# A change to a kernel

A Trainium2 kernel in raw Bass. Each change is traced through the code before it is run; then its result is given, and at the end why.

## The inputs

From the reference program:

~~~python
D_MODEL = 1024
BATCH = 1
SEQ = 512
DEPTH = 2
DEC_BATCH = 8
DEC_SEQ = 1
PAST_LEN = 2048
PAGE_SIZE = 128
PLE_DIM = 256
N_MIXERS = 2
N_A = (DEPTH + 1) // 2
N_B = DEPTH // 2
EPS = 1e-6
ML_HEADS = 4
ML_DV = D_MODEL // ML_HEADS
ML_DK = ML_DV // 2
ML_CHUNK = 64
ML_HK = ML_HEADS * ML_DK
ML_IN = 2 * ML_HK + 2 * D_MODEL + 2 * ML_HEADS
FORGET_BIAS = 3.0
SW_HEADS = 16
SW_KV_HEADS = 4
SW_HD = D_MODEL // SW_HEADS
SW_GROUP = SW_HEADS // SW_KV_HEADS
WINDOW = 128
SW_BLOCK = WINDOW
SW_IN = (SW_HEADS + 2 * SW_KV_HEADS) * SW_HD
ROPE_THETA = 10000.0
D_FF = 2816
CONV_W = 3
kernel_name = "hybrid_mlstm_swa_convffn_decode_step"
_drawn_inputs = setup_inputs
def setup_inputs(seed: int = 0) -> dict:
    key = jax.random.key(seed)
    ks = iter(jax.random.split(key, 32))
    def nrm(shape, scale=1.0):
        return jax.random.normal(next(ks), shape, jnp.float32) * scale
    nbuf = min(WINDOW, PAST_LEN)
    D = D_MODEL
    return {
        "x_prompt": nrm((BATCH, SEQ, D)),
        "x_sample": nrm((DEC_BATCH, DEC_SEQ, D)),
        "p_prompt": nrm((DEPTH, BATCH, SEQ, PLE_DIM)),
        "p_sample": nrm((DEPTH, DEC_BATCH, DEC_SEQ, PLE_DIM)),
        "state_mlstm_C": nrm((N_A, DEC_BATCH, ML_HEADS, ML_DK, ML_DV)),
        "state_mlstm_n": nrm((N_A, DEC_BATCH, ML_HEADS, ML_DK)),
        "state_mlstm_m": nrm((N_A, DEC_BATCH, ML_HEADS)),
        "cache_swa_k": nrm((N_B, DEC_BATCH, nbuf, SW_KV_HEADS, SW_HD)),
        "cache_swa_v": nrm((N_B, DEC_BATCH, nbuf, SW_KV_HEADS, SW_HD)),
        "state_conv": nrm((DEPTH, DEC_BATCH, CONV_W - 1, 2 * D_FF)),
        "g_pre_mix": 1.0 + nrm((DEPTH, D), 0.02),
        "g_post_mix": 1.0 + nrm((DEPTH, D), 0.02),
        "g_pre_ffn": 1.0 + nrm((DEPTH, D), 0.02),
        "g_post_ffn": 1.0 + nrm((DEPTH, D), 0.02),
        "g_ple": 1.0 + nrm((DEPTH, D), 0.02),
        "ml_w_in": nrm((N_A, D, ML_IN), D ** -0.5),
        "ml_b_gate": nrm((N_A, 2 * ML_HEADS), 0.1) + jnp.repeat(jnp.array([0.0, FORGET_BIAS], jnp.float32), ML_HEADS),
        "ml_w_out": nrm((N_A, D, D), D ** -0.5),
        "sw_w_in": nrm((N_B, D, SW_IN), D ** -0.5),
        "sw_sinks": nrm((N_B, SW_HEADS), 0.5),
        "sw_w_out": nrm((N_B, SW_HEADS * SW_HD, D), (SW_HEADS * SW_HD) ** -0.5),
        "ffn_w_up": nrm((DEPTH, D, 2 * D_FF), D ** -0.5),
        "ffn_conv_w": nrm((DEPTH, CONV_W, 2 * D_FF), CONV_W ** -0.5),
        "ffn_conv_b": nrm((DEPTH, 2 * D_FF), 0.02),
        "ffn_w_down": nrm((DEPTH, D_FF, D), D_FF ** -0.5),
        "ple_w_proj": nrm((DEPTH, PLE_DIM, D), PLE_DIM ** -0.5),
        "ple_w_gate": nrm((DEPTH, D, D), D ** -0.5),
    }
def setup_inputs(seed=0):
    import zlib
    import numpy as np
    out = dict(_drawn_inputs(seed))
    spreads = {}
    factors = {'g_post_ffn': 3.377, 'g_ple': 200.0, 'sw_sinks': 8.0}
    for name, (base, spread) in spreads.items():
        noise = np.random.default_rng([zlib.crc32(name.encode()), seed]).standard_normal(out[name].shape)
        drawn = base * np.exp(spread * noise) if base else spread * noise
        out[name] = __import__('jax').numpy.asarray(drawn.astype(out[name].dtype))
    for name, factor in factors.items():
        out[name] = (out[name] * factor).astype(out[name].dtype)
    return out
~~~

## The kernel

This version passes the check below. Parts that the changes do not touch are left out, as marked.

~~~python
from contextlib import ExitStack
import concourse.bass as bass
from concourse import mybir
F32 = mybir.dt.float32
F32R = mybir.dt.float32r
BF16 = mybir.dt.bfloat16
ALU = mybir.AluOpType
ACT = mybir.ActivationFunctionType
AXX = mybir.AxisListType.X
P = 128
D = 1024
KT = D // P
SEQ, DEC = 512, 8
T = SEQ + DEC
HT = T // 2
NL = 2
# ... lines 17 to 19 left out
NB = SEQ // P
HD = 64
NKV, NG = 4, 4
NQ = NKV * NG
QK_SCALE = float(HD) ** -0.5
PAST, WINDOW, THETA = 2048, 128, 10000.0
FT = 22
UP = 2 * FT
# ... lines 28 to 31 left out
NEG = -1.0e30
# ... lines 33 to 88 left out
G_PRE_MIX, G_POST_MIX, G_PRE_FFN, G_POST_FFN, G_PLE = range(5)
C_IDENT, C_ONES, C_CAUSAL, C_BAND = 0, P, 2 * P, 3 * P
# ... lines 91 to 96 left out
class Chain:
    def __init__(self, eng, sem):
        self.eng, self.sem, self.n = eng, sem, 0
    def did(self, ins):
        ins.then_inc(self.sem, 1)
        self.n += 1
    def link(self, ins):
        self.did(ins)
        self.eng.wait_ge(self.sem, self.n)
def build(nc, g):
    with ExitStack() as ctx:
        def at(name, shape, offset, dt=F32):
# ... lines 109 to 134 left out
        def weight_slot(i, region):
            wH.append(region(f"wH{i}", [P, blocks[i] * P], F32R))
            where = region.top
# ... lines 138 to 142 left out
        cg = sb("cg", [P, T])
        cv = sb("cv", [P, T])
# ... lines 145 to 147 left out
        rstd = sb("rstd", [P, T])
# ... lines 149 to 156 left out
        sst = sb("sst", [P, 8])
        ident = const[:, C_IDENT:C_IDENT + P]
# ... lines 159 to 224 left out
        sw = Region(low_at)
        vs = sw("vs", [P, 2, T])
        vst = sw("vst", [P, NB, NKV * HD])
        assert sw.top <= arena
# ... lines 229 to 243 stand in the diff
        vc = at("vc", [P, DEC, NKV * HD], vc_at)
        cos_t = sw("cos_t", [P, T])
        sin_t = sw("sin_t", [P, T])
        qpad = sw("qpad", [P, DEC * (2 * P + NQ)])
        vnew = sw("vnew", [DEC, NKV * HD])
# ... lines 249 to 255 stand in the diff
        spT = u[:, 1, 2:2 + 2 * P]
        tile = [psum(f"tile{k}", [P, 2, 512]) for k in range(2)]
        sums = psum("sums", [P, 2, 512])
        side = psum("side", [P, 2, 512])
# ... lines 260 to 266 left out
        s_mm, s_read = sem("chunk_done"), sem("tile_read")
# ... lines 268 to 285 left out
        s_turn, s_trd, s_tra, s_tsr = sem("turned"), sem("turn_read_dve"), sem("turn_read_act"), sem("turn_samples")
# ... lines 287 to 296 left out
        s_swc, s_qz, s_rot, s_rotr, s_swk, s_rope = (sem("window_in"), sem("qpad_zero"), sem("rotated"),
                                                    sem("rot_read"), sem("consts_rounded"), sem("rope_done"))
        s_vt, s_vtr, s_qp, s_sps, s_sz, s_se = (sem("v_turned"), sem("v_turn_read"), sem("qpad_ready"),
# ... lines 300 to 302 left out
        s_z, s_soft, s_norm, s_tu, s_tua, s_tud, s_pv, s_or = (
# ... lines 304 to 315 left out
        def halves(ap):
            return ap.rearrange("p (q t) -> p q t", q=2)
        def bank(stage, c):
            if stage[:2] == "up":
                return side if c == 2 else tile[c % 2 if c < SPLIT else (c + 1) % 2]
            if stage[:4] == "down":
                return tile[(c + 1) % 2]
            if stage[:3] == "ple":
                return side if c == 2 else tile[(c + 1) % 2 if c < SPLIT else c % 2]
            if stage == "kv":
                return side if c == 2 else tile[c % 2 if c < SPLIT else (c + 1) % 2]
            return tile[c % 2]
        def square(stage, q, k):
            if stage[:2] == "up":
                return squares_up[int(stage[2])][:, KT * q + k, :]
            if q == 0 and k < KT // 2:
                return sg[k // 2][:, tokens(k % 2)]
# ... lines 333 to 342 stand in the diff
        @block.sync
        def _(sp):
            sp.dma_start(h[:, 0:2, :], g.x[:, 0:2, :]).then_inc(s_x, 16)
            sp.dma_start(raw[0][:, 0:KT // 2 * P], g.weights["kv"][0, :, 0:KT // 2 * P]).then_inc(s_raw0, 16)
# ... lines 347 to 381 left out
            for k0, k1 in ((0, 4), (4, 6), (6, 7)):
                sp.wait_ge(s_h, KT + k1)
                sp.dma_start(g.y[:, k0:k1, :], h[:, k0:k1, :]).then_inc(s_ystored, 16)
# ... lines 385 to 391 left out
        def _(pool):
# ... lines 393 to 412 left out
            for n in range(NH):
                pool.dma_start(mspread[n], g.m_rows[n:n + 1, :].to_broadcast([P, SEQ])).then_inc(s_mspread, 16)
# ... lines 415 to 472 left out
        def _(act):
# ... lines 474 to 482 left out
            def root(stage, q, dst):
                act.wait_ge(s_ss, SUM[stage, q])
                nc.scalar.activation(dst[:, tokens(q)], sums[:, q, 0:HT], ACT.Sqrt, bias=eps[:, 0:1],
                                     scale=1.0 / D).then_inc(s_root, 1)
            def pre_root(stage, q):
                act.wait_ge(s_squ, KT + PREROOT[stage, q])
                nc.scalar.activation(rstd[:, tokens(q)], sums[:, q, 0:HT], ACT.Sqrt, bias=eps[:, 0:1],
                                     scale=1.0 / (32 * D)).then_inc(s_rootp, 1)
# ... lines 491 to 493 left out
            def inputs(stage, k, q, layer, norm):
                act.wait_ge(s_added, ADD0[POST[stage]] + KT * q + k + 1)
                nc.scalar.activation(xH[:, k, tokens(q)], h[:, k, tokens(q)], ACT.Copy,
                                     scale=gains[:, layer, norm, k:k + 1]).then_inc(s_xh, 1)
# ... lines 498 to 521 left out
            for k in range(KT):
# ... lines 523 to 533 left out
                nc.scalar.activation(xH[:, k, :], h[:, k, :], ACT.Copy,
                                     scale=gains[:, 0, G_PRE_MIX, k:k + 1]).then_inc(s_xh, 1)
# ... lines 536 to 539 left out
            nc.scalar.activation(halves(rstd[:]), sums[:, :, 0:HT], ACT.Sqrt, bias=eps[:, 0:1],
                                 scale=1.0 / (32 * D)).then_inc(s_root, 1)
# ... lines 542 to 551 left out
            def decays(n):
# ... lines 553 to 556 left out
                for j in range(NB):
                    bias = acol[:, j, n:n + 1]
                    last = nc.scalar.activation(prob[:, n % 2, at0:at0 + P], cg[:, j * P:j * P + P],
# ... lines 560 to 569 left out
            def numerators(n):
                for i, b in enumerate(reversed(range(NB))):
# ... lines 572 to 574 left out
                    nc.scalar.activation(ytok[:, b, :], num_bank(e)[:, 0:DV], ACT.Copy,
                                         scale=rden[:, (NB * n + i) % (2 * NB):(NB * n + i) % (2 * NB) + 1]
# ... lines 577 to 602 left out
            def feed_forward(layer, mixer, y, beside):
# ... lines 604 to 648 left out
                for c in range(UP):
                    if c > SPLIT:
                        high(*ahead(up, c + 2))
                    r, dst = c % 2, (cg, cv)[c % 2]
# ... lines 653 to 660 left out
                    nc.scalar.activation(dst[:], u[:, r, 2:], ACT.Identity, bias=taps[:, r, 3:4],
                                         scale=taps[:, r, 2:3]).then_inc(s_ca, 1)
# ... lines 663 to 678 left out
                def p_copy(j):
                    for q in range(2):
# ... lines 681 to 684 left out
                        nc.scalar.activation(pwo[:, j, tokens(q)], p_bank(j)[:, q, 0:HT], ACT.Copy).then_inc(s_pwr, 1)
# ... lines 686 to 724 left out
                def sigmoid(c):
                    act.wait_ge(s_read, READ0[ple] + c + 1)
                    nc.scalar.activation(sg[c % 4], sg[c % 4], ACT.Sigmoid).then_inc(s_sig, 1)
                def last_sigmoid():
                    for q in range(2):
                        act.wait_ge(s_read, READ0[ple] + KT + q)
                        nc.scalar.activation(sg[3][:, tokens(q)], sg[3][:, tokens(q)], ACT.Sigmoid).then_inc(s_sig, 1)
                def next_high(c):
                    if layer + 1 < NL:
                        act.wait_ge(s_h, KT * layer + c + 1)
                        nc.scalar.activation(pxH[:, c, :], h[:, c, :], ACT.Copy,
                                             scale=gains[:, layer + 1, G_PRE_MIX, c:c + 1]).then_inc(s_xh, 1)
                        if c >= 2:
                            act.wait_ge(s_acc, ACC0["qkv"] + c)
# ... lines 739 to 756 left out
            act.wait_ge(s_swc, 16 * 5)
            act.wait_ge(s_const_rest, 16)
            nc.scalar.activation(identB[:], ident, ACT.Copy).then_inc(s_swk, 1)
            nc.scalar.activation(bandB[:], band, ACT.Copy).then_inc(s_swk, 1)
            load_sqrt()
            def rotate(t):
                act.wait_ge(s_read, READ0["qkv"] + t + 1)
                if t > 3:
                    act.wait_ge(s_rotr, t - 3)
                half = HD // 2
                for i in range(P // half):
                    last = nc.scalar.activation(rotated[half * i:half * i + half, t % 2, :],
# ... lines 769 to 797 stand in the diff
                act.wait_ge(s_or, 4 * gp + 4)
                for k in (2 * gp, 2 * gp + 1):
                    nc.scalar.activation(xH[:, k, 0:SEQ], att[:, k, 0:SEQ], ACT.Copy).then_inc(s_xh, 1)
# ... lines 801 to 807 stand in the diff
                    act.wait_ge(s_satt, 1)
                    nc.scalar.activation(xH[:, :, SEQ:T], att[:, :, SEQ:T], ACT.Copy).then_inc(s_xh, 1)
            for c in range(COUNT["qkv"]):
                g = c - FIRST
# ... lines 812 to 820 left out
                if c == 0:
                    act.wait_ge(s_ss, SUM["qkv", 0])
                    nc.scalar.activation(halves(rstd[:]), sums[:, :, 0:HT], ACT.Sqrt, bias=eps[:, 0:1],
                                         scale=1.0 / D).then_inc(s_root, 1)
# ... lines 825 to 844 left out
        def _(pe):
# ... lines 846 to 872 left out
            def free_after(stage, k0):
                r = READ0[stage]
                if stage[:2] == "up" or stage[:3] == "ple" or stage == "kv":
                    pe.wait_ge(s_read, r + (k0 - 2 if k0 < SPLIT + 2 else k0 - 1))
                elif r + k0 >= 2:
                    pe.wait_ge(s_read, r + k0 - 1)
# ... lines 879 to 887 left out
            def square_sum(stage, q):
                pe.wait_ge(s_psumr, PREROOT[stage, q])
                nc.tensor.matmul(sums[:, q, 0:HT], ones, square(stage, q, 0), start=True, stop=True).then_inc(s_squ, 1)
# ... lines 891 to 902 left out
            X = (xH, xL)
# ... lines 904 to 957 left out
            def memory_query(b):
                pe.wait_ge(s_cnew, b + 1)
                for n in range(NH):
                    mm = nc.tensor.matmul(sums[32 * n:32 * n + DEC, 0, 0:DV], qmask[:, b % 2, n, :],
                                          cring[:, b % 2, n, :], start=b == 0, stop=b == DEC - 1,
                                          skip_group_check=True)
# ... lines 964 to 1114 left out
            def feed_forward(layer, mixer, beside):
# ... lines 1116 to 1147 left out
                for k0 in range(KT - 1):
                    for part in range(2):
# ... lines 1150 to 1153 left out
                        if part == 0:
                            if k0 < 2:
                                pe.wait_ge(s_read, READ0[up] + UP - 1 + k0)
                            else:
                                pe.wait_ge(s_yr, YREAD0[down] + k0 - 1)
# ... lines 1159 to 1217 left out
            def turn_values():
                pe.wait_ge(s_read, READ0["qkv"] + 2)
                pe.wait_ge(s_side, KT)
                pe.wait_ge(s_root, ROOT["qkv", 0])
                for i in range(2):
                    for b in range(NB):
                        mm = nc.tensor.transpose(side[:, i, b * P:b * P + P], vs[:, i, b * P:b * P + P], ident)
                    mm.then_inc(s_vt, 1)
                for i in range(2):
                    mm = nc.tensor.transpose(sums[0:DEC, 0, i * P:i * P + P], vs[:, i, SEQ:T], ident)
# ... lines 1228 to 1283 stand in the diff
                pe.wait_ge(s_soft, 4 * NB - 1)
                for c in range(c0, c1):
                    mm = nc.tensor.matmul(tile[0][:, 1, 0:WINDOW + 1], qpad[:, c * P:c * P + P], kc[:, c // 2, c % 2, :],
                                          start=(c == 0), stop=(c == 2 * DEC - 1), skip_group_check=True)
                if c1 == 2 * DEC:
                    mm.then_inc(s_sps, 1)
            def sample_turn():
                pe.wait_ge(s_spn, 2)
                nc.tensor.transpose(side[:, 0, 0:P], sp[:, 0:P], ident)
                nc.tensor.matmul(side[:, 0, P:2 * P], ones, spd, start=True, stop=True).then_inc(s_spt, 1)
            def sample_weigh():
                pe.wait_ge(s_sptr, 1)
                for c in range(2 * DEC):
                    b, G = divmod(c, 2)
# ... lines 1298 to 1300 left out
            groups = 4 * NB
            for c in range(COUNT["qkv"]):
# ... lines 1303 to 1311 left out
                if g > 0:
                    pe.wait_ge(s_soft, g)
                chunk("qkv", c, (pxH, pxL), fresh=c == 0, between=attend)
                if c == 0:
                    pe.wait_ge(s_acc, ACC0["qkv"] + KT + 1)
# ... lines 1317 to 1341 left out
        def _(dve):
            chain = Chain(dve, s_dve)
            def low(stage, k):
# ... lines 1345 to 1347 left out
                nc.vector.tensor_tensor(wL[j][:, 0:n], raw[j][:, 0:n], wH[j][:, 0:n].bitcast(F32),
                                        ALU.subtract).then_inc(s_low, 1)
# ... lines 1350 to 1361 left out
            def residual(post, pre, y, layer, g_post, g_pre):
                def step(k, q):
                    n = ADD0[post] + KT * q
                    if k < KT:
                        if n + k >= 2:
                            dve.wait_ge(s_added, n + k - 1)
                        nc.vector.scalar_tensor_tensor(
                            out=update(k), in0=y[:, k, tokens(q)], scalar=gains[:, layer, g_post, k:k + 1],
                            in1=cg[:, tokens(q)], op0=ALU.mult, op1=ALU.mult).then_inc(s_update, 1)
                    if 1 <= k <= KT:
                        dve.wait_ge(s_update, n + k)
                        nc.vector.tensor_tensor(h[:, k - 1, tokens(q)], h[:, k - 1, tokens(q)], update(k - 1), ALU.add
                                                ).then_inc(s_added, 1)
# ... lines 1375 to 1384 stand in the diff
                nc.vector.tensor_tensor(dst[:, tokens(0)], bank(stage, c)[:, 0, 0:HT], rstd[:, tokens(0)], ALU.mult)
            def second_read(stage, c, dst):
                dve.wait_ge(s_mm, CHUNK0[stage] + c + 1)
                nc.vector.tensor_tensor(dst[:, tokens(1)], bank(stage, c)[:, 1, 0:HT], rstd[:, tokens(1)], ALU.mult
                                        ).then_inc(s_read, 1)
                dve.wait_ge(s_read, READ0[stage] + c + 1)
# ... lines 1391 to 1419 left out
            nc.vector.tensor_copy(halves(acc[:]), sums[:, :, 0:HT]).then_inc(s_partr, 1)
# ... lines 1421 to 1464 left out
            def gate_columns():
# ... lines 1466 to 1471 left out
                nc.vector.tensor_tensor(wcol[:], acol[:], rs[:, 0, 0:NH].unsqueeze(1).to_broadcast([P, NB, NH]),
                                        ALU.subtract).then_inc(s_dml, 1)
            def turn_read(i):
# ... lines 1475 to 1478 left out
                if i % 4 == 3:
                    dst = (ktoks, vtoks, vtoks)[i // 4][:].rearrange("b n d -> b (n d)")
# ... lines 1481 to 1504 left out
            def new_memory(b):
# ... lines 1506 to 1514 left out
                for n in range(NH):
                    last = nc.vector.scalar_tensor_tensor(
# ... lines 1517 to 1559 left out
            def gated(n):
                dve.wait_ge(s_numt, n + 1)
                for half in range(2):
                    o = kvq[:, NH + 2 * n + half, 0:SEQ]
                    last = nc.vector.tensor_tensor(o, turned_num(half), o, ALU.mult)
# ... lines 1565 to 1633 left out
            def feed_forward(layer, mixer, y, beside):
# ... lines 1635 to 1684 left out
                def conv(c):
                    r, dst = c % 2, (cg, cv)[c % 2]
# ... lines 1687 to 1714 left out
                for c in range(COUNT[down] - 2):
# ... lines 1716 to 1719 left out
                    if c % 2:
# ... lines 1721 to 1723 left out
                        nc.vector.tensor_tensor(acc[:], acc[:], sq[:, k % 2, :], ALU.add).then_inc(s_acc, 1)
# ... lines 1725 to 1748 left out
                last = layer + 1 == NL
                if not last:
                    clear_acc()
                def embed_square(c):
                    dve.wait_ge(s_psq, c + 1)
                    dve.wait_ge(s_acc, ACC0["qkv"] + c + 1)
                    nc.vector.tensor_tensor(acc[:], acc[:], sq[:, c % 2, :], ALU.add).then_inc(s_acc, 1)
                def gated_sum(c):
# ... lines 1757 to 1760 left out
                    nc.vector.tensor_tensor(cv[:], sg[c % 4], pwo[:, c, :], ALU.mult).then_inc(s_side, 1)
                    dve.wait_ge(s_side, KT * layer + c + 1)
                    nc.vector.tensor_tensor(h[:, c, :], h[:, c, :], cv[:], ALU.add).then_inc(s_h, 1)
                    if not last:
                        if c:
                            embed_square(c - 1)
                        dve.wait_ge(s_xh, XSET["qkv"] + c + 1)
# ... lines 1768 to 1771 left out
                def last_chunk():
                    n, c = KT * (layer + 1), KT - 1
                    dve.wait_ge(s_h, n - 1)
                    for q in range(2):
# ... lines 1776 to 1779 left out
                        nc.vector.tensor_tensor(sg[3][:, tokens(q)], bank(ple, c)[:, q, 0:HT], rstd[:, tokens(q)], ALU.mult
                                                ).then_inc(s_read, 1)
# ... lines 1782 to 1802 left out
                if last:
                    last_chunk()
                else:
                    gate_read(7)
                    gated_sum(7)
                    embed_square(KT - 1)
# ... lines 1809 to 1816 stand in the diff
                    dve.wait_ge(s_rope, t - 2)
# ... lines 1818 to 1824 stand in the diff
                    nc.vector.tensor_copy(vst[:, :, i * P:i * P + P], side[:, i, :].rearrange("p (b c) -> p b c", b=NB)
                                          ).then_inc(s_vtr, 1)
                dve.wait_ge(s_vt, 3)
                nc.vector.tensor_copy(vnew[:], sums[0:DEC, 0, 0:2 * P]).then_inc(s_vtr, 1)
            def sample_queries():
                dve.wait_ge(s_rope, 2 + KT)
                dve.wait_ge(s_qz, 1)
                nc.vector.tensor_copy(kc[:, :, :, WINDOW], qk[:, 0:2, SEQ:T].rearrange("p g b -> p b g"))
                by_sample = qpad[:].rearrange("p (b m) -> p b m", b=DEC)
                for G in range(2):
# ... lines 1835 to 1850 stand in the diff
                chain.link(nc.vector.tensor_tensor(sst[:, 5:6], sst[:, 3:4], sst[:, 4:5], ALU.add))
                chain.link(nc.vector.reciprocal(sst[:, 6:7], sst[:, 5:6]))
                nc.vector.tensor_scalar(sp, sp, sst[:, 6:7], None, ALU.mult).then_inc(s_spn, 1)
                dve.wait_ge(s_spn, 1)
                nc.vector.tensor_scalar(spd, ident, sp[:, WINDOW:WINDOW + 1], None, ALU.mult).then_inc(s_spn, 1)
            def sample_turn_read():
                dve.wait_ge(s_spt, 1)
                nc.vector.tensor_copy(spT, side[:, 0, 0:2 * P]).then_inc(s_sptr, 1)
# ... lines 1859 to 1864 left out
            def sample_attention():
                dve.wait_ge(s_spv, 1)
                chain.link(nc.vector.tensor_tensor(cv[:, 0:P], cv[:, 0:P], side[:, 1, 0:P], ALU.add))
                for half in range(2):
                    r = slice(HD * half, HD * half + HD)
                    for G in range(2):
                        last = nc.vector.tensor_copy(att[r, 4 * G:4 * G + 4, SEQ:T],
# ... lines 1872 to 1907 stand in the diff
                    dve.wait_ge(s_xh, XSET["sout"] + k + 1)
                    nc.vector.tensor_tensor(xL[:, k, 0:SEQ], att[:, k, 0:SEQ], xH[:, k, 0:SEQ].bitcast(F32), ALU.subtract
                                            ).then_inc(s_xr, 1)
            def sample_steps(c):
# ... lines 1912 to 1917 left out
                if c == 5:
                    dve.wait_ge(s_xh, XSET["sout"] + KT + 1)
                    nc.vector.tensor_tensor(xL[:, :, SEQ:T], att[:, :, SEQ:T], xH[:, :, SEQ:T].bitcast(F32), ALU.subtract
                                            ).then_inc(s_xr, 1)
            for c in range(COUNT["qkv"]):
# ... lines 1923 to 1929 stand in the diff
                    turned_values()
                g = c + 1 - FIRST
                if 0 < g < BESIDE:
                    turn_read(g - 1)
# ... lines 1934 to 1960 left out
def _weight_chunks(np, w, groups):
# ... lines 1962 to 1964 left out
    return np.ascontiguousarray(c.transpose(2, 1, 0, 3).reshape(len(groups), P, k * P))
def _features(np, x):
    return np.ascontiguousarray(x.T.reshape(-1, P, x.shape[0]).transpose(1, 0, 2))
def _constants(np):
    c = np.zeros((P, C_ALL), np.float32)
    r = np.arange(P)
# ... lines 1971 to 1978 stand in the diff
        c[[b, 32 + b, 64 + b], C_THREE + b] = 1.0
        c[:, C_EYE + b * DEC + b] = 1.0
    half = HD // 2
    inv = np.float32(THETA) ** (-np.arange(half, dtype=np.float32) / np.float32(half))
# ... lines 1983 to 1986 left out
def kernel(**inputs):
# ... lines 1988 to 1994 left out
    both = lambda x, y: _features(np, np.concatenate([x, y], axis=0))
# ... lines 1996 to 2003 left out
    qkv = seq((NQ + NKV) * HD, 2) + seq(NQ * HD, 2) + list(qcols.reshape(KT, P))
# ... lines 2005 to 2032 left out
    data["kc_in"] = np.ascontiguousarray(
        a["cache_swa_k"][0].reshape(DEC, WINDOW, 2, 2, HD).transpose(3, 4, 0, 2, 1).reshape(P, DEC, 2, WINDOW))
    data["vc_in"] = np.ascontiguousarray(a["cache_swa_v"][0].reshape(DEC, WINDOW, NKV * HD).transpose(1, 0, 2))
    data["conv_prev"] = np.ascontiguousarray(
        a["state_conv"].reshape(NL, DEC, CW - 1, 2, FT, P).transpose(0, 5, 4, 3, 2, 1).reshape(NL, P, UP, CW - 1, DEC))
    taps = np.concatenate([a["ffn_conv_w"], a["ffn_conv_b"][:, None]], axis=1)
    data["convw"] = np.ascontiguousarray(
# ... lines 2040 to 2047 stand in the diff
            "c_s": (DEC, P, NH, DV), "n_s": (P, NH, DEC), "k_s": (P, DEC, 2, WINDOW),
            "v_s": (WINDOW, DEC, NKV * HD)}
    nc = bacc.Bacc("TRN2", target_bir_lowering=False, num_devices=1)
# ... lines 2051 to 2059 left out
    rows = o["newrows"].reshape(NL, P, FT, 2, 2 + DEC).transpose(0, 4, 3, 2, 1).reshape(NL, 2 + DEC, UP * P)
    old = o["conv_old"].reshape(NL, P, FT, 2, DEC).transpose(0, 4, 3, 2, 1).reshape(NL, DEC, UP * P)
    heads = lambda x: x.reshape(2, HD, 2, WINDOW).transpose(3, 2, 0, 1).reshape(1, 1, WINDOW, NKV, HD)
# ... lines 2063 to 2071 left out
    return tuple(np.ascontiguousarray(x) for x in outputs)
~~~

## The check

Each version is built for the chip and then run in the instruction-level simulator with its race detector on. The run must end, and the outputs must be finite and agree with the reference within bounds. A version can fail by a data race, a semaphore race, a deadlock, NaN or inf, wrong values, a read of memory that it has not written, or a refusal by the build. The simulator fills memory that was never written with NaN and refuses most reads of bytes that still belong to an earlier tile.

## Change 1, to the kernel above

~~~diff
--- before.py
+++ after.py
@@ -229,15 +229,18 @@
         att = at("att", [P, KT, T], xL_at)
         sw = Region(xH_at)
         soft_early = sw("soft_early", [P, 2, 4, 2 * P])
-        softT_early = sw("softT_early", [P, 2, 4, 2 * P])
+        softT_early = sw("softT_early", [P, 2, 2, 4 * P])
         assert sw.top <= xL_at
         sw = Region(arena + size([P, KT, T]))
         soft_late = sw("soft_late", [P, 2, 4, 2 * P])
-        softT_late = sw("softT_late", [P, 2, 4, 2 * P])
+        softT_late = sw("softT_late", [P, 2, 2, 4 * P])
         assert sw.top <= after_px
         sw = Region(after_px)
         y_sw = at("y_sw", [P, KT, T], arena)
         qk = sw("qk", [P, 2 + KT, T])
+        pairs = qk[:, 2:2 + KT, :].rearrange("p (g i) t -> p g (i t)", i=2)
+        queries = pairs[:, :, 0:2 * SEQ]
+        sample_pairs = pairs[:, :, 2 * SEQ:2 * T]
         assert sw.top >= em.top
         vc_at = extra_at + (NEXTRA - 1) * 2 * KT * P * 4
         kc = sw("kc", [P, DEC, 2, WINDOW + 1])
@@ -249,7 +252,7 @@
         sinks = sw("sinks", [P, NQ + 1])
         identB = sw("identB", [P, P], BF16)
         bandB = sw("bandB", [P, 2 * P], BF16)
-        sm = sw("sm", [P, 2, 4, 4])
+        sm = sw("sm", [P, 2, 2, 4])
         assert sw.top <= vc_at
         sp = u[:, 0, 2:3 + WINDOW]
         spd = u[:, 0, 4 + WINDOW:4 + WINDOW + P]
@@ -333,10 +336,14 @@
             return squares_ple[:, KT * q + k - KT // 2, :]
         def p_bank(j):
             return (side, tile[0])[j % 2]
+        def first_key(gi):
+            return HD if gi % 4 == 0 else 0
         def soft_of(gi):
             return (soft_early if gi < BESIDE else soft_late)[:, gi % 2]
         def softT_of(gi):
             return (softT_early if gi < BESIDE else softT_late)[:, gi % 2]
+        def turned(gi):
+            return P if gi % 4 == 0 else 0
         def unit_bank(c, q):
             n = (KT * q + c) % 4
             return tile[n // 2][:, n % 2, 0:HT]
@@ -769,29 +776,27 @@
                                                 u[half * (i ^ 1):half * (i ^ 1) + half, t % 2, 0:T], ACT.Copy)
                 last.then_inc(s_rot, 1)
             def exps(gi):
-                w0 = P if gi % 4 == 0 else 0
+                w = slice(first_key(gi), 3 * HD + 1)
                 act.wait_ge(s_z, gi + 1)
                 if gi >= 2:
                     act.wait_ge(s_tu, gi - 1)
                 k = gi % 2
                 for c in range(4):
-                    nc.scalar.activation(soft_of(gi)[:, c, w0:], tile[k][:, c // 2, (c % 2) * 2 * P + w0:(c % 2 + 1) * 2 * P],
-                                         ACT.Exp, bias=sm[:, k, 0, c:c + 1], scale=QK_SCALE,
-                                         accum_out=sm[:, k, 3, c:c + 1])
-                nc.scalar.activation(sm[:, k, 2, :], sm[:, k, 1, :], ACT.Exp).then_inc(s_soft, 1)
+                    last = nc.scalar.activation(
+                        soft_of(gi)[:, c, w], tile[k][:, c // 2, :].rearrange("p (c s) -> p c s", c=2)[:, c % 2, w],
+                        ACT.Exp, bias=sm[:, k, 0, c:c + 1], accum_out=sm[:, k, 1, c:c + 1])
+                last.then_inc(s_soft, 1)
             def turn_read(gi):
                 act.wait_ge(s_tu, gi + 1)
                 if gi >= 2:
                     act.wait_ge(s_pv, gi - 1)
-                lo = 1 if gi % 4 == 0 else 0
-                nc.scalar.activation(softT_of(gi)[:, 0:2, lo * P:].rearrange("p c (b t) -> p c b t", t=P),
-                                     side[:, 0, :].rearrange("p (c b t) -> p c b t", c=2, b=2)[:, :, lo:, :],
-                                     ACT.Copy).then_inc(s_tua, 1)
+                n = slice(turned(gi), 3 * P)
+                nc.scalar.activation(softT_of(gi)[:, 0, n], side[:, 0, n], ACT.Copy).then_inc(s_tua, 1)
             def att_read(gi):
                 gp, n = divmod(gi, 4)
                 act.wait_ge(s_pv, gi + 1)
-                nc.scalar.activation(att[:, 2 * gp:2 * gp + 2, n * P:n * P + P],
-                                     sums[:, gi % 2, 0:2 * P].rearrange("p (c t) -> p c t", c=2),
+                nc.scalar.activation(att[:, 2 * gp:2 * gp + 2, n * P:n * P + P].rearrange("p c (e t) -> p c e t", e=2),
+                                     sums[:, :, 0:P].rearrange("p e (c t) -> p c e t", c=2),
                                      ACT.Copy).then_inc(s_or, 1)
             groups = 4 * NB
             def x_high(gp):
@@ -801,7 +806,7 @@
             def sample_exps():
                 act.wait_ge(s_sz, 1)
                 nc.scalar.activation(sp, tile[0][:, 1, 0:WINDOW + 1], ACT.Exp, bias=sst[:, 1:2],
-                                     scale=QK_SCALE, accum_out=sst[:, 3:4]).then_inc(s_se, 1)
+                                     accum_out=sst[:, 3:4]).then_inc(s_se, 1)
                 nc.scalar.activation(sst[:, 4:5], sst[:, 2:3], ACT.Exp).then_inc(s_se, 1)
             def x_high_samples(c):
                 if c == 4:
@@ -1228,56 +1233,83 @@
                 mm.then_inc(s_vt, 1)
             def window_scores(gi):
                 gp, n = divmod(gi, 4)
-                lo = 1 if n == 0 else 0
                 if gi <= BESIDE:
                     pe.wait_ge(s_read, READ0["qkv"] + FIRST + gi)
                 if gi == 0:
                     pe.wait_ge(s_swk, 2)
+                    pe.wait_ge(s_swc, 16 * 5)
                 pe.wait_ge(s_rope, 4 + 2 * gp)
                 if gi >= 2:
                     pe.wait_ge(s_soft, gi - 1)
-                for i in range(2):
-                    nc.tensor.matmul(tile[gi % 2][:, i, :].rearrange("p (c s) -> p c s", c=2)[:, :, lo * P:],
-                                     identB[:], bandB[:, lo * P:].unsqueeze(1).to_broadcast([P, 2, (2 - lo) * P]),
-                                     start=True, stop=False, skip_group_check=True)
-                for i in range(2):
+                banks = [tile[gi % 2][:, half, :].rearrange("p (c s) -> p c s", c=2) for half in range(2)]
+                for e in range(2):
                     for half in range(2):
-                        ti = 2 * gp + i
                         r = slice(HD * half, HD * half + HD)
-                        mm = nc.tensor.matmul(tile[gi % 2][:, half, i * 2 * P + lo * P:(i + 1) * 2 * P],
-                                              qk[r, 2 + ti, n * P:n * P + P],
-                                              qk[r, ti // 4, (n - 1 + lo) * P:(n + 1) * P],
-                                              start=False, stop=(i == 1), skip_group_check=True)
+                        m = 2 * n + e
+                        k0 = max(HD * m - P, 0)
+                        nc.tensor.matmul(banks[half][:, e, 2 * HD - HD * m + k0:3 * HD], queries[r, gp, m * P:m * P + P],
+                                         qk[r, gp // 2, k0:HD * m + HD], start=e == 0, stop=False,
+                                         skip_group_check=True)
+                for half in range(2):
+                    if n == 0:
+                        nc.tensor.matmul(banks[half][:, 0, HD:2 * HD], identB[:], bandB[:, P:P + HD],
+                                         start=False, stop=False, skip_group_check=True)
+                        nc.tensor.matmul(banks[half][:, :, 2 * HD:3 * HD], identB[:],
+                                         bandB[:, HD:P].unsqueeze(1).to_broadcast([P, 2, HD]),
+                                         start=False, stop=False, skip_group_check=True)
+                    else:
+                        nc.tensor.matmul(banks[half].rearrange("p c (b s) -> p c b s", s=HD)[:, :, 0:3:2, :], identB[:],
+                                         bandB[:, 0:P].rearrange("p (b s) -> p b s", s=HD).unsqueeze(1)
+                                         .to_broadcast([P, 2, 2, HD]),
+                                         start=False, stop=False, skip_group_check=True)
+                for half in range(2):
+                    mm = nc.tensor.matmul(banks[half][:, :, 3 * HD:3 * HD + 1], ident,
+                                          sinks[:, 4 * gp + 2 * half:4 * gp + 2 * half + 2].unsqueeze(2),
+                                          start=False, stop=True, skip_group_check=True)
                 mm.then_inc(s_score, 1)
             def turn(gi):
-                lo = 1 if gi % 4 == 0 else 0
                 pe.wait_ge(s_norm, gi + 1)
                 if gi >= 1:
                     pe.wait_ge(s_tua, gi)
                     pe.wait_ge(s_tud, gi)
-                for c in range(4):
-                    for b in range(lo, 2):
-                        mm = nc.tensor.transpose(side[:, c // 2, ((c % 2) * 2 + b) * P:((c % 2) * 2 + b + 1) * P],
-                                                 soft_of(gi)[:, c, b * P:b * P + P], ident)
+                soft = soft_of(gi)
+                for half in range(2):
+                    if gi % 4 > 0:
+                        nc.tensor.transpose(side[:, half, 0:P], soft[:, 2 * half, 0:P], ident)
+                    nc.tensor.transpose(side[:, half, 2 * P:3 * P], soft[:, 2 * half + 1, HD:HD + P], ident)
+                for half in range(2):
+                    mm = nc.tensor.matmul(side[0:HD, half, P:2 * P], soft[:, 2 * half, P:P + HD], ident,
+                                          start=True, stop=True, skip_group_check=True)
+                    if gi % 4 > 0:
+                        mm = nc.tensor.matmul(side[HD:P, half, P:2 * P], soft[:, 2 * half + 1, 0:HD], ident,
+                                              start=True, stop=True, skip_group_check=True)
                 mm.then_inc(s_tu, 1)
             def weigh(gi):
                 gp, n = divmod(gi, 4)
-                lo = 1 if n == 0 else 0
                 pe.wait_ge(s_tua, gi + 1)
                 pe.wait_ge(s_tud, gi + 1)
-                if gi >= 2:
-                    pe.wait_ge(s_or, gi - 1)
+                if gi >= 1:
+                    pe.wait_ge(s_or, gi)
                 if gi == 0:
                     pe.wait_ge(s_vtr, 3)
-                for i in range(2):
-                    ti = 2 * gp + i
-                    for b in range(lo, 2):
-                        for half in range(2):
-                            head = 2 * (ti // 4) + half
-                            mm = nc.tensor.matmul(sums[HD * half:HD * half + HD, gi % 2, i * P:i * P + P],
-                                                  vst[:, n - 1 + b, head * HD:head * HD + HD],
-                                                  softT_of(gi)[:, 2 * half + i, b * P:b * P + P],
-                                                  start=(b == lo), stop=(b == 1), skip_group_check=True)
+                heads = [slice((2 * (gp // 2) + half) * HD, (2 * (gp // 2) + half + 1) * HD) for half in range(2)]
+                outs = [[sums[HD * half:HD * half + HD, e, 0:P] for e in range(2)] for half in range(2)]
+                lower, upper = slice(0, HD), slice(HD, P)
+                for half in range(2):
+                    nc.tensor.matmul(outs[half][1], vst[:, n, heads[half]], softT_of(gi)[:, half, 2 * P:3 * P],
+                                     start=True, stop=n == 0, skip_group_check=True)
+                if n > 0:
+                    for half in range(2):
+                        nc.tensor.matmul(outs[half][0], vst[:, n - 1, heads[half]], softT_of(gi)[:, half, 0:P],
+                                         start=True, stop=False, skip_group_check=True)
+                for half in range(2):
+                    mm = nc.tensor.matmul(outs[half][0], vst[lower, n, heads[half]], softT_of(gi)[lower, half, P:2 * P],
+                                          start=n == 0, stop=True, skip_group_check=True)
+                if n > 0:
+                    for half in range(2):
+                        mm = nc.tensor.matmul(outs[half][1], vst[upper, n - 1, heads[half]],
+                                              softT_of(gi)[upper, half, P:2 * P],
+                                              start=False, stop=True, skip_group_check=True)
                 mm.then_inc(s_pv, 1)
             def sample_scores(c0, c1):
                 pe.wait_ge(s_qp, 1)
@@ -1375,10 +1407,11 @@
                     if k >= 2:
                         x_low(pre, k - 2, q, layer, g_pre)
                 return step
-            def scaled_read(stage, c, dst, rows=P):
+            def scaled_read(stage, c, dst, rows=P, scale=1.0):
                 dve.wait_ge(s_mm, CHUNK0[stage] + c + 1)
-                nc.vector.tensor_tensor(halves(dst), bank(stage, c)[0:rows, :, 0:HT],
-                                        halves(rstd[0:rows, :]), ALU.mult).then_inc(s_read, 1)
+                nc.vector.scalar_tensor_tensor(out=halves(dst), in0=bank(stage, c)[0:rows, :, 0:HT], scalar=scale,
+                                               in1=halves(rstd[0:rows, :]), op0=ALU.mult, op1=ALU.mult
+                                               ).then_inc(s_read, 1)
                 dve.wait_ge(s_read, READ0[stage] + c + 1)
             def first_read(stage, c, dst):
                 dve.wait_ge(s_ma, MA0[stage] + c + 1)
@@ -1809,8 +1842,7 @@
                     low("qkv", 1)
             feed_forward(0, "mout", y_ml, lambda c: None)
             dve.wait_ge(s_swc, 16 * 5)
-            chain.did(nc.vector.tensor_scalar(sst[:, 7:8], sinks[:, NQ:NQ + 1], -1.0, None, ALU.mult))
-            chain.link(nc.vector.tensor_scalar(sinks[:, 0:NQ], sinks[:, 0:NQ], -1.0, None, ALU.mult))
+            chain.link(nc.vector.tensor_scalar(sst[:, 7:8], sinks[:, NQ:NQ + 1], -1.0, None, ALU.mult))
             def rope(t):
                 dve.wait_ge(s_rot, t - 1)
                 if t > 2:
@@ -1818,7 +1850,16 @@
                 nc.vector.tensor_tensor(cg[:], u[:, t % 2, 0:T], cos_t[:], ALU.mult)
                 nc.vector.tensor_tensor(cv[:], rotated[:, t % 2, :], sin_t[:], ALU.mult).then_inc(s_rotr, 1)
                 dve.wait_ge(s_rotr, t - 1)
-                nc.vector.tensor_tensor(qk[:, t - 2, :], cg[:], cv[:], ALU.add).then_inc(s_rope, 1)
+                if t < 4:
+                    last = nc.vector.tensor_tensor(qk[:, t - 2, :], cg[:], cv[:], ALU.add)
+                else:
+                    gp, i = divmod(t - 4, 2)
+                    nc.vector.tensor_tensor(sample_pairs[:, gp, DEC * i:DEC * i + DEC], cg[:, SEQ:T], cv[:, SEQ:T], ALU.add)
+                    last = nc.vector.tensor_tensor(
+                        queries[:, gp, :].rearrange("p (m i q) -> p m i q", i=2, q=HD)[:, :, i, :],
+                        cg[:, 0:SEQ].rearrange("p (m q) -> p m q", q=HD), cv[:, 0:SEQ].rearrange("p (m q) -> p m q", q=HD),
+                        ALU.add)
+                last.then_inc(s_rope, 1)
             def turned_values():
                 for i in range(2):
                     dve.wait_ge(s_vt, i + 1)
@@ -1835,16 +1876,16 @@
                     for half in range(2):
                         r = slice(HD * half, HD * half + HD)
                         c0 = G * (P + 8) + half * 4
-                        last = nc.vector.tensor_copy(by_sample[r, :, c0:c0 + 4],
-                                                     qk[r, 2 + 4 * G:6 + 4 * G, SEQ:T].rearrange("p j b -> p b j"))
+                        last = nc.vector.tensor_copy(
+                            by_sample[r, :, c0:c0 + 4].rearrange("p b (g i) -> p b g i", i=2),
+                            sample_pairs[r, 2 * G:2 * G + 2, :].rearrange("p g (i b) -> p b g i", i=2))
                 last.then_inc(s_qp, 1)
             nsink = sst[:, 7:8]
             c4 = cv[:, 0:P].rearrange("p (b g e) -> p b g e", b=DEC, g=2)
             def sample_shift():
                 dve.wait_ge(s_sps, 1)
                 chain.link(nc.vector.tensor_reduce(sst[:, 0:1], tile[0][:, 1, 0:WINDOW + 1], AXX, ALU.max, negate=True))
-                chain.link(nc.vector.scalar_tensor_tensor(out=sst[:, 1:2], in0=sst[:, 0:1], scalar=QK_SCALE, in1=nsink,
-                                                          op0=ALU.mult, op1=ALU.min))
+                chain.link(nc.vector.tensor_tensor(sst[:, 1:2], sst[:, 0:1], nsink, ALU.min))
                 nc.vector.tensor_tensor(sst[:, 2:3], sst[:, 1:2], nsink, ALU.subtract).then_inc(s_sz, 1)
             def sample_normalise():
                 dve.wait_ge(s_se, 2)
@@ -1872,36 +1913,29 @@
                                                      c4[r, :, G, 4 * half:4 * half + 4].rearrange("p b j -> p j b"))
                 last.then_inc(s_satt, 1)
             def shift(gi):
-                gp, k = gi // 4, gi % 2
-                w0 = P if gi % 4 == 0 else 0
+                k = gi % 2
+                lo = first_key(gi)
                 dve.wait_ge(s_score, NH + gi + 1)
                 if gi >= 2:
                     dve.wait_ge(s_norm, gi - 1)
-                chain.link(nc.vector.tensor_reduce(
-                    sm[:, k, 0, :], tile[k][:].rearrange("p i (c s) -> p (i c) s", c=2)[:, :, w0:], AXX, ALU.max,
-                    negate=True))
-                ns = sinks[:, 4 * gp:4 * gp + 4]
-                chain.link(nc.vector.scalar_tensor_tensor(out=sm[:, k, 0, :], in0=sm[:, k, 0, :], scalar=QK_SCALE,
-                                                          in1=ns, op0=ALU.mult, op1=ALU.min))
-                nc.vector.tensor_tensor(sm[:, k, 1, :], sm[:, k, 0, :], ns, ALU.subtract).then_inc(s_z, 1)
+                nc.vector.tensor_reduce(
+                    sm[:, k, 0, :], tile[k][:].rearrange("p i (c s) -> p (i c) s", c=2)[:, :, lo:3 * HD + 1],
+                    AXX, ALU.max, negate=True).then_inc(s_z, 1)
             def normalise(gi):
                 k = gi % 2
-                w0 = P if gi % 4 == 0 else 0
+                lo = first_key(gi)
                 dve.wait_ge(s_soft, gi + 1)
-                chain.link(nc.vector.tensor_tensor(sm[:, k, 3, :], sm[:, k, 3, :], sm[:, k, 2, :], ALU.add))
-                chain.link(nc.vector.reciprocal(sm[:, k, 3, :], sm[:, k, 3, :]))
+                chain.link(nc.vector.reciprocal(sm[:, k, 1, :], sm[:, k, 1, :]))
                 for c in range(4):
-                    last = nc.vector.tensor_scalar(soft_of(gi)[:, c, w0:], soft_of(gi)[:, c, w0:], sm[:, k, 3, c:c + 1], None,
-                                                   ALU.mult)
+                    last = nc.vector.tensor_scalar(soft_of(gi)[:, c, lo:3 * HD], soft_of(gi)[:, c, lo:3 * HD],
+                                                   sm[:, k, 1, c:c + 1], None, ALU.mult)
                 last.then_inc(s_norm, 1)
             def turn_read(gi):
                 dve.wait_ge(s_tu, gi + 1)
                 if gi >= 2:
                     dve.wait_ge(s_pv, gi - 1)
-                lo = 1 if gi % 4 == 0 else 0
-                nc.vector.tensor_copy(softT_of(gi)[:, 2:4, lo * P:].rearrange("p c (b t) -> p c b t", t=P),
-                                      side[:, 1, :].rearrange("p (c b t) -> p c b t", c=2, b=2)[:, :, lo:, :]
-                                      ).then_inc(s_tud, 1)
+                n = slice(turned(gi), 3 * P)
+                nc.vector.tensor_copy(softT_of(gi)[:, 1, n], side[:, 1, n]).then_inc(s_tud, 1)
             groups = 4 * NB
             def x_low_att(gp):
                 for k in (2 * gp, 2 * gp + 1):
@@ -1923,7 +1957,7 @@
                 if c == 0:
                     low("qkv", 2)
                     one_over("qkv", 0, rstd[:])
-                scaled_read("qkv", c, vs[:, c, :] if c < 2 else u[:, c % 2, 0:T])
+                scaled_read("qkv", c, vs[:, c, :] if c < 2 else u[:, c % 2, 0:T], scale=QK_SCALE if c >= 4 else 1.0)
                 if 0 < c < COUNT["qkv"] - 1:
                     low(*ahead("qkv", c + 2))
                 if c == 2:
@@ -1971,8 +2005,9 @@
     c[:, C_IDENT:C_IDENT + P] = np.eye(P)
     c[:, C_ONES:C_ONES + P] = 1.0
     c[:, C_CAUSAL:C_CAUSAL + P] = np.where(r[None, :] >= r[:, None], 0.0, NEG)
-    c[:, C_BAND:C_BAND + P] = np.where(r[None, :] >= r[:, None], 0.0, NEG)
-    c[:, C_BAND + P:C_BAND + 2 * P] = np.where(r[None, :] <= r[:, None], 0.0, NEG)
+    query, key = r[:, None] % HD, r[None, :] % HD
+    c[:, C_BAND:C_BAND + P] = np.where(np.where(r[None, :] < HD, key >= query, key <= query), 0.0, NEG)
+    c[:, C_BAND + P:C_BAND + P + HD] = NEG
     for n in range(NH):
         c[n, C_SEL + n * P:C_SEL + n * P + P] = 1.0
     for b in range(DEC):
@@ -2040,8 +2075,9 @@
         taps.reshape(NL, CW + 1, 2, FT, P).transpose(0, 4, 3, 2, 1).reshape(NL, P, UP, CW + 1))
     sk = a["sw_sinks"][0]
     groups = [order[4 * gp + 2 * i + half] for gp in range(NQ // 4) for half in range(2) for i in range(2)]
+    pairs = np.array(groups).reshape(NQ // 4, 2, 2).transpose(2, 0, 1).reshape(2, NQ // 2)
     data["sinks"] = np.ascontiguousarray(np.concatenate(
-        [np.broadcast_to(sk[groups], (P, NQ)), np.tile(sk, DEC)[:, None]], axis=1))
+        [np.repeat(np.repeat(sk[pairs], HD, axis=0), 2, axis=1), np.tile(sk, DEC)[:, None]], axis=1))
     data["const"], data["cos_t"], data["sin_t"] = _constants(np)
     outs = {"y": (P, KT, T), "c_p": (P, NH, DV + 1), "m_all": (NH, 1 + DEC), "k_p": (P, 2, WINDOW),
             "v_p": (P, 2, WINDOW), "newrows": (NL, P, UP, 2 + DEC), "conv_old": (NL, P, UP, DEC),
~~~

### Trace

1. The hunks, in order.
 - softT_early and softT_late go from [P,2,4,256] to [P,2,2,512]. New views `pairs`, `queries` and `sample_pairs` lie on qk[:,2:10,:]. `sm` shrinks to [P,2,2,4].
 - Helpers `first_key` and `turned` are added.
 - ACT: exps, turn_read and att_read change columns; exps and sample_exps lose the scale.
 - PE: window_scores (tile banks 0/1, sink column, new s_swc wait), turn (side), weigh (sums, s_or wait).
 - DVE: scaled_read gains a scale. The sink negation goes. rope, the sample copy, sample_shift, shift, normalise and turn_read change.
 - Host: band constants and sinks layout.

2. Space. softT keeps 2·2·512 = 2·4·256 = 2048 elements, `sm` goes from 32 to 16, and the other names are views. No limit moves up.

3. Query layout. rope(4) has gp=0, i=0 and rope(11) has gp=3, i=1. Each writes `queries[:, gp, :]` as (m i q), so column 128m+64i+q, with m up to 7 and a last column of 1023. Samples go to 1024+8i..1024+8i+7 of the 1040 columns. The two writes are disjoint, and only the later one raises s_rope. Is the sample write covered? Both sit on VectorE, whose queue the Trainium skill (PSUM page) calls strict FIFO, and the increment fires on completion of the later one. The reader `sample_pairs[r, 2 * G:2 * G + 2, :]` as p b g i yields tile 4G+2g+i, the old index. PE waits s_rope 4+2gp, so for gp=0 ropes 2..5 are done. Closed.

4. Scores, n=0. For e=0, m=0, k0=0: output columns 128:192, keys 0:64, start=True. For e=1, m=1, k0=0: columns 64:192 of the second 256, keys 0:128, start=False. Does e=1 overwrite rather than add? The first matmul cleared the whole bank's bits on all four quadrants, so columns not yet written are overwritten. Column group 64:128 of e=0 then gets `bandB[:, P:P + HD]` = NEG on clear bits, while 128:192 of both e gets the key<=query block added. The column at 192 lands on a clear bit and takes the sink. The reduction reads lo=64 to 192 inclusive, all written.

5. Scores, n=1 and n=3. m=2: k0=0, columns 0:192. m=3: k0=64, columns 128-192+64=0:192, keys 64:256. m=7: k0=320, keys 320:512, columns 0:192. The band view `[:, :, 0:3:2, :]` picks 64-blocks 0 and 2, and the moving side is [P,2,2,64], matching it in shape. For block 0, q-k = 128+q'-s, so key>=query gives q-k<=128, the bound the old band had. Block 1 is unmasked with q-k from 1 to 127. Values agree.

6. Do row tiles collide? half=0 reads partitions 0:64 and writes bank 0; half=1 reads 64:128 and writes bank 1. The skill's PSUM page warns only of different row tiles into one bank, and these banks differ. Band and sink matmuls use all 128 rows. In weigh, `lower` goes to sums bank 0 and `upper` to bank 1, also apart.

7. Sinks. Host `pairs` is (i, gp·2+half); repeating 64 rows gives row i·64+q, and repeating columns by 2 gives 4gp+2half+e. PE takes `sinks[:, 4 * gp + 2 * half:...+2]` as e=0,1. ident times it gives each row its own sink. The removed negation was the only in-place write shown, and the DMA is covered by `pe.wait_ge(s_swc, 16 * 5)`, the count DVE uses before its own reads.

8. Shift and exps. Index c=2half+e in both the reduce view and `tile[k][:, c // 2, :]`. The negated maximum includes the sink, so every exponent is at most 0. accum_out sums through column 192, hence the sink is in the denominator. `sm[:, k, 0]` for gi=2: DVE waits s_norm 1, which follows exps(0). `sm[:, k, 1]`: ACT's exps(2) waits s_z 3, behind that same s_norm wait. Each removed chain link stood between two operations of which at least one is also removed; reciprocal remains linked before its use as scalar.

9. Scale. c=4..11 of qkv are queries and get 0.125 exactly once; elsewhere 1.0 changes nothing. scalar_tensor_tensor has one PSUM tensor (bank) and one SBUF tensor (rstd), legal on VectorE. Samples: qpad holds scaled queries, sample_exps drops its scale, and the minimum of -max and -sink is the shift. sst[:,2:3] = shift+sink, right for the extra term.

10. Turn, n=1. soft e=0 columns 0:128 are keys of block n-1; e=1 columns 64:192 are keys of block n. The remaining 64s: e=0 128:192 is the lower half of block n, to side[0:64,half,128:256]; e=1 0:64 is the upper half of n-1, to side[64:128,...]. Matmul with ident as moving operand: lhsT [128,64], output [64,128], a transpose in shape and value. start=True clears only bits; the transposes' bytes stay.

11. For n=0, side[64:128,half,128:256] is not written by turn but is copied by `n = slice(P, 3 * P)`. Never-written bytes? turn_values transposed into side[:, i, 0:512] on all partitions before gi=0, so they are finite old values. For n=0 weigh reads only `softT_of(gi)[lower, ...]` there. ACT reads bank 0, DVE bank 1, and PE returns only after s_tua and s_tud. Closed.

12. Weigh. n=0: bank 1 gets one matmul, start and stop; bank 0 gets the lower one with start=True. n>0: bank 1 starts with vst n, bank 0 starts with vst n-1, then lower adds to bank 0 and upper adds to bank 1. No start=True intervenes in the same bank and quadrants. vst blocks match step 10. att_read maps sums[e][i·64+t] to att[2gp+i][128n+64e+t], correct.

13. sums is now single-buffered: weigh(gi) waits s_or gi, meaning att_read(gi-1) finished reading both banks. At gi=0, s_vtr 3 covers vnew and s_root covers the earlier root. Can the stricter wait hang? It needs ACT to reach att_read(gi-1) without needing PE work placed after weigh(gi). The interleaving lines of ACT and of attend are left out. weigh(gi) already needed turn_read(gi) on ACT, and a step order of exps, turn_read, att_read would satisfy the new wait too. No printed line forms a cycle.

14. softT reuse: turn_read(gi) waits s_pv gi-1, so weigh(gi-2) is done. soft reuse: exps waits s_tu gi-1. tile reuse: window_scores waits s_soft gi-1, after both DVE and ACT reads of that tile. All stand.

15. Forecast: values, masks and layouts agree on every traced trip. The riskiest new access is the sums pair shared by consecutive groups, closed against races by `pe.wait_ge(s_or, gi)`, with a residual chance of a cycle in unprinted ordering. A pass is expected.

Verdict before the run: it passes the check (chance of passing: 84 in 100).

### Result

The version passed the check.

## Why change 1 passed

A near version failed with a data race:

~~~text
PsumBankConflict: PSUM bank conflict (core 0): PE WRITE(sums) and the earlier PE WRITE(sums) both use PSUM bank 5, partitions 0-31, and nothing orders them: the earlier instruction is PE instruction #6063 and engine PE is only synchronized with PE instructions through #6026. PSUM collision: two Tensor Engine matmuls from different row tiles (stationary operands at SBUF partitions 0 and 64, tiling mode 64x64) write the same PSUM bank quadrant (partitions 0-63 and 0-63) without ordering. The PE array runs different row tiles of one tiling mode concurrently; on trn2 this is NRT error 1004 (PSUM_COLLISION) at 4 or more fp32 columns per matmul and silently wrong sums at 1-2 columns.
[cut]
~~~

From that version to this one:

~~~diff
--- before.py
+++ after.py
@@ -797,5 +797,5 @@
                 act.wait_ge(s_pv, gi + 1)
                 nc.scalar.activation(att[:, 2 * gp:2 * gp + 2, n * P:n * P + P].rearrange("p c (e t) -> p c e t", e=2),
-                                     sums[:, gi % 2, 0:2 * P].rearrange("p (e c t) -> p c e t", e=2, c=2),
+                                     sums[:, :, 0:P].rearrange("p e (c t) -> p c e t", c=2),
                                      ACT.Copy).then_inc(s_or, 1)
             groups = 4 * NB
@@ -1289,24 +1289,24 @@
                 pe.wait_ge(s_tua, gi + 1)
                 pe.wait_ge(s_tud, gi + 1)
-                if gi >= 2:
-                    pe.wait_ge(s_or, gi - 1)
+                if gi >= 1:
+                    pe.wait_ge(s_or, gi)
                 if gi == 0:
                     pe.wait_ge(s_vtr, 3)
                 heads = [slice((2 * (gp // 2) + half) * HD, (2 * (gp // 2) + half + 1) * HD) for half in range(2)]
-                outs = [sums[HD * half:HD * half + HD, gi % 2, 0:2 * P] for half in range(2)]
+                outs = [[sums[HD * half:HD * half + HD, e, 0:P] for e in range(2)] for half in range(2)]
                 lower, upper = slice(0, HD), slice(HD, P)
                 for half in range(2):
-                    nc.tensor.matmul(outs[half][:, P:2 * P], vst[:, n, heads[half]], softT_of(gi)[:, half, 2 * P:3 * P],
+                    nc.tensor.matmul(outs[half][1], vst[:, n, heads[half]], softT_of(gi)[:, half, 2 * P:3 * P],
                                      start=True, stop=n == 0, skip_group_check=True)
                 if n > 0:
                     for half in range(2):
-                        nc.tensor.matmul(outs[half][:, 0:P], vst[:, n - 1, heads[half]], softT_of(gi)[:, half, 0:P],
-                                         start=False, stop=False, skip_group_check=True)
+                        nc.tensor.matmul(outs[half][0], vst[:, n - 1, heads[half]], softT_of(gi)[:, half, 0:P],
+                                         start=True, stop=False, skip_group_check=True)
                 for half in range(2):
-                    mm = nc.tensor.matmul(outs[half][:, 0:P], vst[lower, n, heads[half]], softT_of(gi)[lower, half, P:2 * P],
-                                          start=False, stop=True, skip_group_check=True)
+                    mm = nc.tensor.matmul(outs[half][0], vst[lower, n, heads[half]], softT_of(gi)[lower, half, P:2 * P],
+                                          start=n == 0, stop=True, skip_group_check=True)
                 if n > 0:
                     for half in range(2):
-                        mm = nc.tensor.matmul(outs[half][:, P:2 * P], vst[upper, n - 1, heads[half]],
+                        mm = nc.tensor.matmul(outs[half][1], vst[upper, n - 1, heads[half]],
                                               softT_of(gi)[upper, half, P:2 * P],
                                               start=False, stop=True, skip_group_check=True)
~~~

The riskiest place is `weigh`, where new 64-row matmuls read `vst[lower, n, ...]` (start partition 0) and `vst[upper, n - 1, ...]` (start partition 64). They are different row tiles that PE may run at once. The PSUM page's rule, repeated by the message, is that different row tiles of one tiling mode must not write one bank and quadrant unordered.

The line that keeps them apart is `outs = [[sums[HD * half:HD * half + HD, e, 0:P] for e in range(2)] for half in range(2)]`: lower writes `outs[half][0]`, upper writes `outs[half][1]`, two different 2 KiB banks of `sums`.

The near version used `sums[..., gi % 2, 0:2 * P]`, so lower wrote columns 0:128 and upper 128:256 of one bank. Its message names `sums`, bank 5, operands at partitions 0 and 64, mode 64x64, partitions 0-63: this fits lower and upper of half 0 for a group with n > 0, the likely pair. Disjoint columns did not help.

Using both banks for every group removes the alternation, so `pe.wait_ge(s_or, gi)` from gi = 1 must follow the read of group gi-1. Each bank also gets its own first `start=True`: `outs[half][0]` at vst n-1 when n > 0, otherwise `start=n == 0`.

The trace in hindsight. Step 6 decided it: "`lower` goes to sums bank 0 and `upper` to bank 1, also apart"; steps 12 and 13 closed the start flags and the reuse of `sums`. Step 7's "The removed negation was the only in-place write shown" holds for `sinks`, its subject; it does not hold for `sm`, since the old `shift` also rewrote `sm[:, k, 0, :]` in place. Step 11 holds, and printed lines give its order for gi=0: VectorE runs `turned_values()` at c == 2, before the read of chunk 5 that rope(5) needs, and `window_scores(0)` waits for s_rope 4, which includes rope(5). Step 13 left the ACT and PE interleaving open; the result settles that no deadlock arises in the simulator. Behaviour on a chip: not run.

To carry over. When a change splits a TensorE contraction into partition halves, check that matmuls of one tiling mode whose operands start at partitions 0 and 64 write different PSUM banks or quadrants unless ordered, since disjoint columns are not enough; then recheck the reuse wait and first-start flag of each bank.
